# A change to a kernel

A Trainium2 kernel in Tile. Each change is traced through the code before it is run; then its result is given, and at the end why.

## The inputs

From the reference program:

~~~python
D_MODEL = 1024
BATCH = 1
SEQ = 1024
DEPTH = 2
DEC_BATCH = 8
DEC_SEQ = 4
PAST_LEN = 4096
PAGE_SIZE = 128
HEAD_DIM = 128
N_DIL_HEADS = 4
DIL_GROUPS = ((128, 1), (512, 4), (2048, 16))
N_GROUPS = len(DIL_GROUPS)
DIL_SPAN = 128
ATT_WIDTH = N_DIL_HEADS * HEAD_DIM
N_CROSS_HEADS = 4
CROSS_WIDTH = N_CROSS_HEADS * HEAD_DIM
N_MEM = 256
ROT_DIM = HEAD_DIM // 4
ROPE_THETA = 500000.0
S5_WIDTH = ATT_WIDTH
S5_GROUP = 16
S5_GROUPS = S5_WIDTH // S5_GROUP
S5_STATE = 64
D_FF = 2816
CONV_W = 3
BLOCK = 128
EPS = 1e-6
NEG = -1e30
N_A_LAYERS = (DEPTH + 1) // 2
N_B_LAYERS = DEPTH // 2
QKV_WIDTH = 3 * N_GROUPS * ATT_WIDTH
IN_A = QKV_WIDTH + CROSS_WIDTH
IN_B = S5_WIDTH + CROSS_WIDTH
MIX_OUT = ATT_WIDTH + CROSS_WIDTH
SCALE = HEAD_DIM ** -0.5
kernel_name = 'dilated_s5_hybrid_decode_step'
~~~

The reference program's inputs, by name, type and shape:

~~~text
x_prompt: float32 [1, 1024, 1024]
x_sample: float32 [8, 4, 1024]
cache_win0_kv: float32 [1, 8, 128, 2, 4, 128]
cache_win1_kv: float32 [1, 8, 512, 2, 4, 128]
cache_win2_kv: float32 [1, 8, 2048, 2, 4, 128]
cache_mem_kv: float32 [2, 8, 256, 2, 4, 128]
state_s5: float32 [1, 8, 2, 32, 64]
state_ffn_conv: float32 [2, 8, 2, 5632]
mem_prompt: float32 [1, 256, 1024]
g_mix: float32 [2, 1024]
g_ffn: float32 [2, 1024]
w_in_a: float32 [1, 1024, 5120]
g_q_dil: float32 [1, 3, 128]
g_k_dil: float32 [1, 3, 128]
w_in_b: float32 [1, 1024, 1024]
s5_lam_re: float32 [1, 32, 64]
s5_lam_im: float32 [1, 32, 64]
s5_log_dt: float32 [1, 32]
s5_b_re: float32 [1, 32, 64, 16]
s5_b_im: float32 [1, 32, 64, 16]
s5_c_re: float32 [1, 32, 16, 64]
s5_c_im: float32 [1, 32, 16, 64]
s5_d: float32 [1, 32, 16]
w_glu: float32 [1, 512, 512]
b_glu: float32 [1, 512]
g_mem: float32 [2, 1024]
w_mem_kv: float32 [2, 1024, 1024]
g_q_cross: float32 [2, 128]
g_k_cross: float32 [2, 128]
w_out: float32 [2, 1024, 1024]
w_up: float32 [2, 1024, 5632]
conv_w: float32 [2, 3, 5632]
conv_b: float32 [2, 5632]
w_down: float32 [2, 2816, 1024]
~~~

## The kernel

This version passes the check below. Parts that the changes do not touch are left out, as marked.

~~~python
import math
from collections import deque
from contextlib import ExitStack
import numpy as np
import concourse.bass as bass
import concourse.tile as tile
from concourse import mybir
F32 = mybir.dt.float32
F32R = mybir.dt.float32r
I32 = mybir.dt.int32
AF = mybir.ActivationFunctionType
ALU = mybir.AluOpType
AX = mybir.AxisListType
P = 128
D = 1024
NPR = 1024
# ... lines 17 to 86 left out
def token_order(g):
    r = GROUPS[g][1]
    n = np.arange(NPR)
    l = NPR // r
    return ((n % l) * r + n // l).reshape(8, P)
class Meter:
# ... lines 93 to 106 left out
    def ready(self, aps, eng="tensor"):
        t = 0.0
        for ap in aps:
            lo, hi = self.span(ap)
            for a, b, w, e in self.written.get(ap.tensor.name, ()):
                if a < hi and b > lo:
                    t = max(t, w + (0.2 if e != eng else 0.12 if eng == "vector" else 0.06))
# ... lines 114 to 130 left out
    def note(self, eng, op, args, kw):
# ... lines 132 to 135 left out
        n = out.free_size()
        src = next((a for a in ins if a.free_size() >= n), out)
        start = max(self.t[eng], self.ready(ins, eng), *(self.used.get(o.tensor.name, 0.0) if o.space == bass.MemoryType.PSUM else 0.0 for o in outs))
        if op == "dma_start":
            if out.space != bass.MemoryType.DRAM:
                start = max(start, self.t["tensor"] - 4.0)
            self.t[eng] = start + (0.6 if eng == "gpsimd" else 0.05)
            self.dma[eng] = max(self.dma.get(eng, 0.0), self.t[eng] + 1.6) + n * out.ap[0][1] * 4 / 350e3
            end = self.dma[eng] + 0.2
        else:
            if eng == "tensor":
                wide = ins[0].dtype == F32
                turn = op == "transpose"
                cost = 0.107 if turn else max(n * 4 / 2400 + 0.008, 0.107) + 0.03 if wide else max(n / 2400, 0.025) + 0.0025
            elif eng == "scalar":
                vecs = sum(hasattr(kw.get(x), "tensor") for x in ("scale", "bias", "accum_out"))
                cost = (0.051 if src.space == bass.MemoryType.PSUM else 0.094) + n * 0.833e-3 + 0.0935 * vecs
            elif eng == "gpsimd":
# ... lines 154 to 159 left out
            end = self.t[eng] = start + cost
        for o in outs:
            lo, hi = self.span(o)
            w = self.written.setdefault(o.tensor.name, [])
            w[:] = [x for x in w if not (lo <= x[0] and x[1] <= hi)] + [(lo, hi, end, eng if op != "dma_start" else "dma")]
# ... lines 165 to 179 left out
class Lane:
# ... lines 181 to 195 left out
    def side(self):
        return self.has(DVE) or self.has(ACT) or self.has(POOL)
DVE, ACT, POOL, WAIT = "vector", "scalar", "gpsimd", "wait"
class Kernel:
    def __init__(self, ctx, tc, I, O, dbg=None):
        self.m = Meter(tc.nc)
        self.tc, self.nc, self.I, self.O = tc, self.m, I, O
        self.cp = ctx.enter_context(tc.tile_pool(name="cp", bufs=1))
        self.sb = ctx.enter_context(tc.tile_pool(name="sb", bufs=1))
        self.dr = ctx.enter_context(tc.tile_pool(name="dr", bufs=1, space=bass.MemoryType.DRAM))
# ... lines 206 to 225 left out
    def S(self, shape=(P, 256), dt=F32):
        return self._t("S", shape, dt, 14)
# ... lines 228 to 231 left out
    def pm(self, shape=(P, 512), hold=False):
        self.uid += 1
        if self.idle and self.m.bank_free("d", PD) < self.m.bank_free("m", PM):
            t = self.psd.tile(list(shape), F32, tag="d", name=f"pd{self.uid}")
            self.m.bank("d", PD, t, hold)
        else:
            t = self.psm.tile(list(shape), F32, tag="m", name=f"pm{self.uid}")
            self.m.bank("m", PM, t, hold)
        return t
# ... lines 241 to 290 left out
    def until(self, done):
        self.idle = True
        while not done():
            self.pump(True)
        self.idle = False
# ... lines 296 to 309 left out
        self.nc.scalar.copy(out=hi, in_=raw)
        self.wlate[i] = raw
        self.wsp[i] = (hi, lo)
    def wlow(self, i, eng=None):
        hi, lo = self.wsp[i]
        (eng or self.nc.vector).tensor_tensor(out=lo, in0=self.wlate.pop(i), in1=hi.bitcast(F32), op=ALU.subtract)
# ... lines 316 to 322 left out
    def wneed(self, i, eng=None):
# ... lines 324 to 339 left out
        mm(ps, wh, ah, start=start, stop=False, **kw)
        mm(ps, wh, al, start=False, stop=False, **kw)
        mm(ps, wl, ah, start=False, stop=stop, **kw)
# ... lines 343 to 361 left out
        ps = self.dense(kt, lambda k: (hi[:, k, :], lo[:, k, :]), aat, cgs, along)
        self.pump()
        return ps
    def rstd_small(self, ssq, shape, inv_n, n=P):
# ... lines 366 to 369 left out
        stt = nc.vector.scalar_tensor_tensor
# ... lines 371 to 388 left out
        self.ident = self.c("ident")
# ... lines 390 to 397 left out
        ps = self.pm()
# ... lines 399 to 453 left out
        for hf in range(2):
# ... lines 455 to 546 left out
    def x_turn(self):
# ... lines 548 to 550 left out
        for i in range(9):
# ... lines 552 to 555 left out
            for hf in range(2):
# ... lines 557 to 560 left out
                dst = self.xa[hf][:, :, r0:r0 + n]
# ... lines 562 to 629 left out
        self.nc.scalar.copy(out=hi, in_=src)
# ... lines 631 to 677 left out
    def norm_group(self, i, sq, g, keep):
# ... lines 679 to 682 left out
        pt, rs, dgs = self.pm((P, 3, 64), True), self.T((P, 3)), []
# ... lines 684 to 703 left out
        for k in range(10):
# ... lines 705 to 718 left out
            if k >= 2:
                eng = nc.vector if self.m.t["vector"] + 1.0 < self.m.t["gpsimd"] else nc.gpsimd
# ... lines 721 to 755 left out
    def cross_evac(self, l, h, ps, q, qs, sqs):
        nc = self.nc
        sq = [self.S((P, 256)) for _ in range(4)]
        sv = [None] * 8
        for i, (c0, n) in enumerate(CG):
            n = min(n, NPR - c0)
# ... lines 762 to 773 left out
        ps = self.pm((P, 8, 64))
# ... lines 775 to 780 left out
    def cross_p(self, h, b0, q, a, done, kmt, kv, dst):
# ... lines 782 to 786 left out
        for st in range(b0, b0 + 5):
            ps = self.pm(hold=True)
            if st < b0 + 4:
                nc.tensor.matmul(ps[:, :256], q[:, st * P:(st + 1) * P], kmt[:, h, :], start=True, stop=True)
            if st > b0:
                for kb in range(2):
                    nc.tensor.matmul(ps[:, 256:384], kv[kb][:, h * P:(h + 1) * P], t[:, kb, :], start=kb == 0, stop=kb == 1)
            if st < b0 + 4:
# ... lines 795 to 799 left out
            if st < b0 + 4:
                w = self.S((P, 256))
                nc.scalar.activation(out=w, in_=ps[:, :256], func=AF.Exp, scale=a[:, st:st + 1], bias=nb, accum_out=sm)
            if st > b0:
                nc.scalar.copy(out=q[:, (st - 1) * P:st * P], in_=ps[:, 256:384])
            self.m.let_go(ps)
            if st < b0 + 4:
# ... lines 807 to 811 left out
                for kb in range(2):
                    self.nc.tensor.transpose(p2[:, 0, kb * P:(kb + 1) * P], w[:, kb * P:(kb + 1) * P], self.ident)
                yield ACT, p2
                t = self.S((P, 2, P))
# ... lines 816 to 822 stand in the diff
        ps = self.pm((P, 8, 64))
        for h in range(4):
            nc.tensor.matmul(ps[h * 32:(h + 1) * 32, 0, :], sqs[:, h, :], self.c("ones", 0, 64), start=True, stop=True)
        rs = self.rstd_small(ps[:, 0, 0:1], (P, 1), 1.0 / HD)
# ... lines 827 to 837 left out
        def half(e):
            for s in range(2):
                fetch(e, s)
            for b in range(e, NB, ways):
# ... lines 842 to 844 left out
                for kb in range(2):
                    pk = self.pm((P, 4, P), True)
                    for h in range(4):
                        self.nc.tensor.transpose(pk[:, h, :], k[:, kb, h, :], self.ident)
# ... lines 849 to 864 left out
                w = self.S((P, 256))
# ... lines 866 to 869 left out
                for kb in range(2):
                    self.nc.tensor.transpose(p2[:, 0, kb * P:(kb + 1) * P], w[:, kb * P:(kb + 1) * P], self.ident)
                yield ACT, p2
                t = self.S((P, 2, P))
# ... lines 874 to 876 left out
                po = self.pm(hold=True)
                for h in range(4):
                    for kb in range(2):
                        nc.tensor.matmul(po[h * 32:(h + 1) * 32, :P], t[:, kb, h * 32:(h + 1) * 32], v[:, kb, h, :], start=kb == 0, stop=kb == 1)
                if b + ways < NB:
                    fetch(b + ways, 1)
                yield DVE, po
                nc.vector.tensor_tensor(out=o, in0=po[:, :P], in1=o, op=ALU.add)
                self.m.let_go(po)
# ... lines 886 to 898 left out
        yield o
        po = self.pm((P, 4, P))
        self.nc.tensor.transpose(po[:, 0, :], o, self.ident)
# ... lines 902 to 908 stand in the diff
            self.lanes[lanes[n % len(lanes)]].append(self.cross_p(hd, b0, *cq[hd], kmt, kv, xo[hd]))
    def rope(self, x, nb, n, cos, sin):
        nc = self.nc
        xv = x[:, :, 0:32].rearrange("p b (h f) -> p b h f", h=2)
        t1, t2 = self.S((P, nb, 2, 16))[:n], self.S((P, nb, 2, 16))[:n]
        cb = cos.unsqueeze(2).to_broadcast([n, nb, 2, 16])
# ... lines 915 to 917 left out
        nc.vector.tensor_tensor(out=xv[:, :, 0, :], in0=t1[:, :, 0, :], in1=t2[:, :, 0, :], op=ALU.subtract)
# ... lines 919 to 927 left out
    def to_win(self, g, h, s, t):
        nc = self.nc
        o = self.O[f"p_win{g}"][0, 0, :, s, h, :]
# ... lines 931 to 938 left out
    def attn(self, g, h, f, rt, gb):
        nc = self.nc
        cos, sin = rt[:, 0], rt[:, 1]
        def load(fm, t, hf):
            ps = self.pm((P, 4, P))
            for i in range(4):
                self.nc.tensor.transpose(ps[:, i, :], fm[:, (hf * 4 + i) * P:(hf * 4 + i + 1) * P], self.ident)
            nc.scalar.copy(out=t[:, hf * 4:hf * 4 + 4, :], in_=ps)
        def normed(ts, gain):
            ss = self.T((P, 2, 8))
            for s, t in enumerate(ts):
                for hf in range(2):
                    yield t[:, hf * 4:hf * 4 + 4, :]
                    for i in range(hf * 4, hf * 4 + 4):
# ... lines 953 to 955 left out
            for s, t in enumerate(ts):
# ... lines 957 to 961 left out
        def turn(t, d, hf):
            ps = self.pm((P, 4, P))
            for i in range(4):
                self.nc.tensor.transpose(ps[:, i, :], t[:, hf * 4 + i, :], self.ident)
            nc.scalar.copy(out=d[:, hf * 512:(hf + 1) * 512], in_=ps)
        toks = []
        for s in range(3):
# ... lines 969 to 971 left out
            for hf in range(2):
                yield f[s]
                load(f[s], t, hf)
# ... lines 975 to 982 left out
        for t in (qt, kt):
            d = self.B((P, NPR))
            for hf in range(2):
                yield t
                turn(t, d, hf)
# ... lines 988 to 991 left out
    def scores(self, g, h, part, qT, kT, vt):
# ... lines 993 to 995 left out
        og = self.og[g][h]
        yield qT, kT
        for j in (part, part + 2):
            blocks = [(e, 2 * j + e, 0 if two(2 * j + e) else P) for e in range(2)]
            s, o = self.pm((P, 2, 256), True), self.S((P, 2, 130))
# ... lines 1001 to 1004 left out
            nb, w = self.T((P, 2)), [self.S((P, 256)) for _ in range(2)]
# ... lines 1006 to 1014 left out
            p2, t = self.pm((P, 2, 2, P), True), [self.S((P, 2, P)) for _ in range(2)]
            for e, i, lo in blocks:
                for kb in range(lo // P, 2):
                    self.nc.tensor.transpose(p2[:, e, kb, :], w[e][:, kb * P:(kb + 1) * P], self.ident)
# ... lines 1019 to 1024 left out
            po = self.pm((P, 4, P), True)
            for e, i, lo in blocks:
                for kb in range(lo // P, 2):
                    nc.tensor.matmul(po[:, e, :], t[e][:, kb, :], vt[:, i - 1 + kb, :], start=kb == lo // P, stop=kb == 1)
            yield ACT, po
# ... lines 1030 to 1042 stand in the diff
        x01, x2 = self.B((P, 2, 4, 130)), self.B((P, 4, 130))
        for g, t in ((0, x01[:, 0]), (1, x01[:, 1]), (2, x2)):
            self.nc.sync.dma_start(out=t, in_=self.og[g][h].rearrange("(b p) x -> p b x", p=P)[:, i * 4:i * 4 + 4])
        return x01, x2
    def combine_head(self, h, halves=(0, 1)):
        while self.scored[h] < 6:
            yield WAIT
        for i in halves:
            x01, x2 = self.combine_load(h, i)
# ... lines 1052 to 1058 stand in the diff
        while j and self.sw_done < 12:
            yield WAIT
        t = self.L((P, 2, 2, NT), F32R) if j else self.A((P, 2, 2, NT))
        self.mix.append(t)
        self.lanes[8].append(self.swa_final(j, t))
        for h in range(2 * j, 2 * j + 2):
            while self.scored[h] < 8:
                yield WAIT
            r = self.B((P, NPR))
            self.nc.sync.dma_start(out=r, in_=self.xm[h])
            yield from self.split(r, t[:, 0, h % 2, :NPR], t[:, 1, h % 2, :NPR])
        self.mixed = j + 1
    def split(self, src, hi, lo):
        yield ACT, src
        self.nc.scalar.copy(out=hi, in_=src)
        yield DVE, hi
        eng = self.nc.vector if self.m.t["vector"] < self.m.t["gpsimd"] + 1.0 else self.nc.gpsimd
        eng.tensor_tensor(out=lo, in0=src, in1=hi.bitcast(F32), op=ALU.subtract)
    def combine(self, row, x01, x2):
# ... lines 1078 to 1081 left out
        tt = nc.vector.tensor_tensor
        tt(out=mx, in0=xs[0][:, :, 128], in1=xs[1][:, :, 128], op=ALU.max)
        tt(out=mx, in0=mx, in1=xs[2][:, :, 128], op=ALU.max)
        for g in range(3):
            tt(out=f[:, g, :], in0=xs[g][:, :, 128], in1=mx, op=ALU.subtract)
# ... lines 1087 to 1091 left out
        tt(out=den, in0=fs[:, 0, :], in1=fs[:, 1, :], op=ALU.add)
        tt(out=den, in0=den, in1=fs[:, 2, :], op=ALU.add)
        nc.vector.reciprocal(out=rc, in_=den)
        tt(out=f, in0=f, in1=rc.unsqueeze(1).to_broadcast([P, 3, 4]), op=ALU.mult)
        yield DVE
        for g in range(3):
            x = xs[g][:, :, 0:P]
            nc.gpsimd.tensor_tensor(out=x, in0=x, in1=f[:, g, :].unsqueeze(2).to_broadcast([P, 4, P]), op=ALU.mult)
# ... lines 1100 to 1104 left out
        ps = self.pm((P, 4, P), True)
        for h in range(4):
            self.nc.tensor.transpose(ps[:, h, :], y[:, h, 0:P], self.ident)
        yield ACT, ps
        nc.scalar.copy(out=row, in_=ps)
# ... lines 1110 to 1120 left out
    def swa_prep(self, g, h, sm, gb):
# ... lines 1122 to 1126 left out
        ps = self.pm((P, 4, P))
        st, sv = self.S((NSM, 2, P)), self.M((NSM, P))
        for s in range(3):
            self.nc.tensor.transpose(ps[:NSM, s, :], sm[:, s, :], self.ident)
        nc.scalar.copy(out=st, in_=ps[:NSM, 0:2, :])
        nc.scalar.copy(out=sv, in_=ps[:NSM, 2, :])
# ... lines 1133 to 1154 left out
    def swa(self, g, h):
# ... lines 1156 to 1198 left out
        for idx, (s, ci) in enumerate(order):
# ... lines 1200 to 1203 left out
            if s == 1 and ci == 0:
# ... lines 1205 to 1207 left out
                mo, so = self.sw_m[:, x0:x1], self.sw_s[:, x0:x1]
# ... lines 1209 to 1236 left out
    def swa_final(self, j, dst):
# ... lines 1238 to 1241 left out
        ps = self.pm((P, 4, P))
        self.nc.tensor.transpose(ps[:8, 0, :], self.sw_m[:, j * 8:j * 8 + 8], self.ident)
        self.nc.tensor.transpose(ps[:8, 1, :], self.sw_s[:, j * 8:j * 8 + 8], self.ident)
        mt, stt = self.M((8, P)), self.M((8, P))
        nc.scalar.copy(out=mt, in_=ps[:8, 0, :])
        nc.scalar.copy(out=stt, in_=ps[:8, 1, :])
# ... lines 1248 to 1261 left out
        ps = self.pm()
# ... lines 1263 to 1269 left out
        ps = self.pm((P, 8, 64))
# ... lines 1271 to 1280 left out
    def exp_exact(self, out, x, z):
        nc = self.nc
        ts, stt = nc.vector.tensor_scalar, nc.vector.scalar_tensor_tensor
        xc, n, r, p = z(), z(), z(), z()
        ts(out=xc, in0=x, scalar1=-87.0, scalar2=88.0, op0=ALU.max, op1=ALU.min)
        ts(out=n, in0=xc, scalar1=1.0 / math.log(2.0), scalar2=12582912.0, op0=ALU.mult, op1=ALU.add)
        ts(out=n, in0=n, scalar1=-12582912.0, scalar2=None, op0=ALU.add)
        stt(out=r, in0=n, scalar=-0.693359375, in1=xc, op0=ALU.mult, op1=ALU.add)
        stt(out=r, in0=n, scalar=2.12194440e-4, in1=r, op0=ALU.mult, op1=ALU.add)
        ts(out=p, in0=r, scalar1=1.0 / 40320, scalar2=None, op0=ALU.mult)
        yield DVE
        for f in (5040, 720, 120, 24, 6, 2, 1):
            stt(out=p, in0=p, scalar=1.0 / f, in1=r, op0=ALU.add, op1=ALU.mult)
        yield DVE
        b = self.T((P, 16), I32)
        ts(out=b, in0=n, scalar1=127.0, scalar2=8388608.0, op0=ALU.add, op1=ALU.mult)
        stt(out=out, in0=p, scalar=1.0, in1=b.bitcast(F32), op0=ALU.add, op1=ALU.mult)
    def sin_of(self, out, th, turn, z):
        nc = self.nc
        ts, stt = nc.vector.tensor_scalar, nc.vector.scalar_tensor_tensor
        n, m, r = z(), z(), z()
        ts(out=n, in0=th, scalar1=1.0 / (2 * math.pi), scalar2=turn, op0=ALU.mult, op1=ALU.add)
        ts(out=n, in0=n, scalar1=12582912.0, scalar2=None, op0=ALU.add)
        ts(out=n, in0=n, scalar1=-12582912.0, scalar2=None, op0=ALU.add)
# ... lines 1305 to 1307 left out
        stt(out=r, in0=n, scalar=-c1, in1=th, op0=ALU.mult, op1=ALU.add)
        stt(out=r, in0=n, scalar=-c2, in1=r, op0=ALU.mult, op1=ALU.add)
        stt(out=r, in0=n, scalar=-c3, in1=r, op0=ALU.mult, op1=ALU.add)
        ts(out=r, in0=r, scalar1=2 * math.pi * turn, scalar2=None, op0=ALU.add)
        ts(out=r, in0=r, scalar1=-3.1415925, scalar2=3.1415925, op0=ALU.max, op1=ALU.min)
        nc.scalar.activation(out=out, in_=r, func=AF.Sin)
    def s5_phases(self, mag, co, si):
        nc = self.nc
        tt = nc.vector.tensor_tensor
# ... lines 1317 to 1321 left out
        f, s1, s2 = self.S((P, 16, 8)), self.S((P, 16, 8)), self.S((P, 16, 8))
# ... lines 1323 to 1330 left out
        def times(ro, io, r, i, r1, i1, n):
            r1, i1 = (t.unsqueeze(2).to_broadcast([P, 16, n]) for t in (r1, i1))
# ... lines 1333 to 1335 left out
            tt(out=u, in0=u, in1=v, op=ALU.subtract)
# ... lines 1337 to 1362 left out
    def s5_rot(self, a, b):
        tt = self.nc.gpsimd.tensor_tensor
        for i in range(16):
            yield POOL, a[0], a[1], b[0], b[1]
            o, t = self.S((P, 2, 8, 16)), self.S((P, 2, 8, 16))
            ar, ai = (a[j][:, i, 0:8].unsqueeze(2).to_broadcast([P, 8, 16]) for j in range(2))
            xr, xi = (b[j][:, i, 0:16].unsqueeze(1).to_broadcast([P, 8, 16]) for j in range(2))
            tt(out=o[:, 0], in0=ar, in1=xr, op=ALU.mult)
            tt(out=t[:, 0], in0=ai, in1=xi, op=ALU.mult)
            yield POOL
            tt(out=o[:, 1], in0=ar, in1=xi, op=ALU.mult)
            tt(out=t[:, 1], in0=ai, in1=xr, op=ALU.mult)
            yield POOL
# ... lines 1376 to 1381 stand in the diff
        self.d_win = self.dr.tile([P, 16, 2, P], F32, name="d_win")
        self.d_rot = self.dr.tile([P, 16, 2, P], F32, name="d_rot")
        self.d_cl = self.dr.tile([P, 16, 2, P], F32, name="d_cl")
        self.d_t = self.dr.tile([P, 32, P], F32, name="d_t")
        d_ks = self.dr.tile([16, 32, P], F32, name="d_ks")
        zt = [self.S((P, 16, 16)) for _ in range(2)]
# ... lines 1388 to 1391 left out
        rows = self.S((16, 2, P))
# ... lines 1393 to 1397 left out
        bre, bim = self.S((P, 16, 16)), self.S((P, 16, 16))
        nc.gpsimd.dma_start(out=bre, in_=I["s5_b_re"][0].rearrange("(i e) p c -> (e p) i c", e=2))
        nc.gpsimd.dma_start(out=bim, in_=I["s5_b_im"][0].rearrange("(i e) p c -> (e p) i c", e=2))
        cn = [self.S((P, 2, P)) for _ in range(2)]
        for ri, nm in enumerate(("s5_c_re", "s5_c_im")):
            v = I[nm][0].rearrange("(f i e) c p -> f e i c p", f=2, e=2)
            for f in range(2):
                for e in range(2):
                    nc.gpsimd.dma_start(out=cn[ri][:, f, e * 64:(e + 1) * 64], in_=v[f, e])
        zero = self.M()
        nc.gpsimd.memset(zero, 0.0)
        nc.gpsimd.dma_start(out=self.d_t, in_=zero.unsqueeze(1).to_broadcast([P, 32, P]))
        yield DVE, ldt
        nc.vector.tensor_copy(out=ldr.rearrange("i (e p) -> i e p", e=2), in_=ldt.unsqueeze(2).to_broadcast([16, 2, 64]))
        yield (rows, ldr, drow, *cn)
        ps = self.pm()
        for j in range(3):
            self.nc.tensor.transpose(ps[:, j * 16:(j + 1) * 16], rows[:, j, :] if j < 2 else ldr, self.ident[:16, :16])
        self.nc.tensor.transpose(ps[:16, 64:96], drow, self.ident[:32, :32])
# ... lines 1417 to 1422 left out
        for j in range(4):
            self.nc.tensor.transpose(pc[:, j, :], cn[j // 2][:, j % 2, :], self.ident)
        bc = self.B((P, 4, 16, 16))
        cre, cim, bbr, bbi = (bc[:, j] for j in range(4))
        nc.scalar.copy(out=cre.rearrange("p i c -> p (i c)"), in_=pc[:, 0:2, :].rearrange("p a b -> p (a b)"))
        nc.scalar.copy(out=cim.rearrange("p i c -> p (i c)"), in_=pc[:, 2:4, :].rearrange("p a b -> p (a b)"))
# ... lines 1429 to 1432 left out
        tt(out=xr, in0=ar, in1=dt, op=ALU.mult)
        tt(out=th, in0=ai, in1=dt, op=ALU.mult)
# ... lines 1435 to 1441 left out
        pwr, pwi = self.S((P, 16, 9)), self.S((P, 16, 9))
# ... lines 1443 to 1445 left out
        tt(out=lr, in0=mag, in1=co, op=ALU.mult)
        tt(out=li, in0=mag, in1=si, op=ALU.mult)
        t1, t2, den, fr, fi, x1 = (z() for _ in range(6))
        tt(out=t1, in0=ar, in1=ar, op=ALU.mult)
        tt(out=t2, in0=ai, in1=ai, op=ALU.mult)
        tt(out=den, in0=t1, in1=t2, op=ALU.add)
        nc.vector.reciprocal(out=den, in_=den)
        ts(out=x1, in0=lr, scalar1=-1.0, scalar2=None, op0=ALU.add)
        tt(out=t1, in0=x1, in1=ar, op=ALU.mult)
        tt(out=t2, in0=li, in1=ai, op=ALU.mult)
        tt(out=t1, in0=t1, in1=t2, op=ALU.add)
        tt(out=fr, in0=t1, in1=den, op=ALU.mult)
        tt(out=t1, in0=li, in1=ar, op=ALU.mult)
        tt(out=t2, in0=x1, in1=ai, op=ALU.mult)
        tt(out=t1, in0=t1, in1=t2, op=ALU.subtract)
        tt(out=fi, in0=t1, in1=den, op=ALU.mult)
        yield DVE
        a, b = z(), z()
        for k in range(2, 9):
# ... lines 1465 to 1468 left out
            tt(out=pwr[:, :, k], in0=a, in1=b, op=ALU.subtract)
# ... lines 1470 to 1477 left out
        ts(out=lm[:, 0, 1, :], in0=pwi[:, :, 4], scalar1=-1.0, scalar2=None, op0=ALU.mult)
        t3 = self.S((P, 16, 16))
        frb, fib = (f.unsqueeze(2).to_broadcast([P, 16, 16]) for f in (fr, fi))
        tt(out=bbr, in0=bre, in1=frb, op=ALU.mult)
        tt(out=t3, in0=bim, in1=fib, op=ALU.mult)
        tt(out=bbr, in0=bbr, in1=t3, op=ALU.subtract)
        tt(out=bbi, in0=bim, in1=frb, op=ALU.mult)
# ... lines 1485 to 1490 stand in the diff
               in1=dT[:, hf * 16:(hf + 1) * 16].unsqueeze(2).to_broadcast([16, 16, 16]), op=ALU.mult)
        prv = [self.S((P, 16, 8)) for _ in range(2)]
        for tau in range(8):
# ... lines 1494 to 1516 stand in the diff
                sl = slice(e * 64, e * 64 + 64)
                for w in range(2):
                    i = q * 2 + w
                    for ri, bb in enumerate((bbr, bbi)):
                        nc.tensor.matmul(ps[:16, w, :], bb[sl, i, :], cl[w][ri][sl, 0:8, :], start=ri == 0, stop=ri == 1)
                ks = self.S((16, 2, P))
                nc.scalar.copy(out=ks, in_=ps[:16, 0:2, :])
                dv = dd[q // 4].rearrange("c (i e) x -> c e i x", e=2)[:, e, (q % 4) * 2:(q % 4) * 2 + 2, :]
                tt(out=ks[:, :, 0:16], in0=ks[:, :, 0:16], in1=dv, op=ALU.add)
                nc.gpsimd.dma_start(out=d_ks.rearrange("c (i e) x -> c e i x", e=2)[:, e, q * 2:q * 2 + 2, :], in_=ks)
                yield
# ... lines 1528 to 1553 stand in the diff
        self.s5r = self.S((P, 2, 16, 8))
        bt = self.s5b
        nc.gpsimd.memset(bt[:, :, :, 8:17], 0.0)
        for hf in range(2):
            r = self.B((16, D))
            nc.sync.dma_start(out=r, in_=I["state_s5"][0].rearrange("b r g p -> (b r) (g p)")[:, hf * D:(hf + 1) * D])
            yield r
            ps = self.pm((P, 32, 16))
            for i in range(8):
                self.nc.tensor.transpose(ps[:, i, :], r[:, i * P:(i + 1) * P], self.ident[:16, :16])
            nc.vector.tensor_copy(out=bt[:, :, hf * 8:hf * 8 + 8, 0:8], in_=ps[:, 0:8, :].rearrange("p i (b r) -> p r i b", r=2))
    def s5_u_evac(self, m, i, ps):
# ... lines 1566 to 1571 left out
        n = min(n, NPR - c0)
        src = ps[:, :n].rearrange("p (c t) -> p c t", t=8)
        dst = up[:, :, c0 // 8:(c0 + n) // 8].rearrange("p t c -> p c t")
        if i == 1:
            nc.vector.tensor_copy(out=dst, in_=src)
        else:
            nc.scalar.copy(out=dst, in_=src)
# ... lines 1579 to 1584 stand in the diff
        nc.sync.dma_start(out=self.d_u[m * P:(m + 1) * P, :, 16:144], in_=up)
        nc.sync.dma_start(out=self.d_u[m * P:(m + 1) * P, :, 0:16], in_=us)
        uv = self.d_u.rearrange("(g c) t x -> t c g x", c=16)
        win, rot = self.B((P, 4, 2, P)), self.B((P, 4, 2, P))
        nc.sync.dma_start(out=win, in_=self.d_win[:, m * 4:m * 4 + 4])
        nc.sync.dma_start(out=rot, in_=self.d_rot[:, m * 4:m * 4 + 4])
        for tau in range(8):
            nc.sync.dma_start(out=self.s5u[tau * 16:(tau + 1) * 16, m * 8:m * 8 + 8], in_=uv[tau][:, m * 8:m * 8 + 8])
        self.lanes[0].append(self.s5_states(m, win, rot))
    def s5_states(self, m, win, rot):
        nc = self.nc
        tt = nc.vector.tensor_tensor
# ... lines 1597 to 1602 left out
        for i in range(i0, i1):
            ps = self.pm((P, 2, 256))
            for e in range(2):
                for ri in range(2):
                    nc.tensor.matmul(ps[e * 64:(e + 1) * 64, ri, :136], win[:, i - i0, ri, e * 64:(e + 1) * 64], u[:, 2 * i + e, 8:144], start=True, stop=True)
# ... lines 1608 to 1612 left out
        wr, wi = (rot[:, :, j, :].unsqueeze(1).to_broadcast([P, 2, 4, P]) for j in range(2))
        t = self.B((P, 2, 4, P))
        for back in range(2):
# ... lines 1616 to 1619 left out
            tt(out=x[:, 0], in0=x[:, 0], in1=t[:, 1], op=ALU.subtract if back else ALU.add)
            tt(out=x[:, 1], in0=x[:, 1], in1=t[:, 0], op=ALU.add if back else ALU.subtract)
            yield DVE
            if not back:
                for ri in range(2):
                    for i in range(i0, i1):
                        y = bt[:, ri, i, 17:145]
                        nc.vector.tensor_tensor_scan(out=y, data0=self.rho[:, i:i + 1].to_broadcast([P, P]), data1=y, initial=0.0, op0=ALU.mult, op1=ALU.add)
        del t, rot, x, wr, wi
        self.lanes[2].append(self.s5_out(m, tl, cl))
    def s5_out(self, m, tl, cl):
# ... lines 1631 to 1635 left out
        for j in range(0, 4, 2):
            ps = [self.pm((P, 2, 256)) for _ in range(2)]
            for w in range(2):
                for e in range(2):
                    nc.tensor.matmul(ps[e][:, w, :144], tl[:, (j + w) * 2 + e, :], ye[:, e, j + w, :], start=True, stop=False)
                for ri in range(2):
                    for e in range(2):
                        sl = slice(e * 64, e * 64 + 64)
                        nc.tensor.matmul(ps[e][:, w, :144], cl[sl, j + w, ri, :], bt[sl, ri, m * 4 + j + w, 0:144], start=False, stop=ri == 1)
            for e in range(2):
                nc.scalar.copy(out=ye[:, e, j:j + 2, :], in_=ps[e][:, :, :144])
            yield y[:, j * 2:j * 2 + 4]
# ... lines 1648 to 1654 stand in the diff
        tt = nc.vector.tensor_tensor
        bt, sr = self.s5b, self.s5r
        while self.s5_done < 4:
            yield WAIT
        sf = self.S((P, 16, 8, 2))
        sfv = sf.rearrange("p i b r -> p r i b")
        for o in range(2):
            yield DVE
            t = self.S((P, 2, 16, 8))
            tt(out=t, in0=bt[:, :, :, 0:8], in1=self.lmat[:, o].unsqueeze(3).to_broadcast([P, 2, 16, 8]), op=ALU.mult)
# ... lines 1665 to 1669 left out
        self.s5u = self.s5b = self.s5r = None
        yield fin
        ps = self.pm((P, 4, P))
# ... lines 1673 to 1679 stand in the diff
                yield sf
                ps = self.pm((P, 4, P))
# ... lines 1682 to 1688 stand in the diff
        self.nc.sync.dma_start(out=y[:, NPR:].rearrange("p (t b) -> p t b", t=4), in_=self.d_y[m * P:(m + 1) * P, 0:4, 0:8])
        return y
    def glu_in(self):
# ... lines 1692 to 1699 left out
    def glu(self):
        nc = self.nc
        self.until(lambda: self.s5_done == 5 and self.s5b is None)
        yh, yl = self.yhl
        mh, ml = self.L((P, 4, NT), F32R), self.L((P, 4, NT), F32R)
        for m in range(4):
# ... lines 1706 to 1711 left out
            for lo, hi, t in ((0, NPR, 8), (NPR, NT, 4)):
# ... lines 1713 to 1716 left out
                nc.vector.scalar_tensor_tensor(out=ls, in0=src, scalar=0.5, in1=hs.bitcast(F32), op0=ALU.mult, op1=ALU.subtract)
# ... lines 1718 to 1726 left out
    def cross_gather(self, xo, l):
# ... lines 1728 to 1730 left out
        ts = deque()
        for h in range(5):
            if h < 4:
                t = self.B()
                self.nc.sync.dma_start(out=t, in_=xo[h])
                ts.append(t)
            if h:
# ... lines 1738 to 1742 left out
                yield from self.split(ts.popleft(), x[:, 0, (h - 1) % 2, :], x[:, 1, (h - 1) % 2, :])
                self.gathered = h
        self.crossed = 10
    def cross_rows(self, k):
        self.until(lambda: self.gathered > k)
        x = self.xhl[k // 2]
        return x[:, 0, k % 2, :], x[:, 1, k % 2, :]
    def conv(self, ct, i, ps, out):
        nc = self.nc
        w = [self.cw[:, j, ct:ct + 1] for j in range(4)]
        stt = nc.vector.scalar_tensor_tensor
        ident = AF.Identity
        if i == 0:
            nc.scalar.activation(out=out[:, 0:352], in_=ps[:, 0:352], func=ident, scale=w[2], bias=w[3])
            stt(out=out[:, 1:352], in0=ps[:, 0:351], scalar=w[1], in1=out[:, 1:352], op0=ALU.mult, op1=ALU.add)
            stt(out=out[:, 2:352], in0=ps[:, 0:350], scalar=w[0], in1=out[:, 2:352], op0=ALU.mult, op1=ALU.add)
# ... lines 1759 to 1761 left out
        nc.scalar.activation(out=o, in_=ps[:, 2:2 + n], func=ident, scale=w[2], bias=w[3])
        stt(out=o, in0=ps[:, 1:1 + n], scalar=w[1], in1=o, op0=ALU.mult, op1=ALU.add)
        stt(out=o, in0=ps[:, 0:n], scalar=w[0], in1=o, op0=ALU.mult, op1=ALU.add)
# ... lines 1765 to 1769 left out
        nc.scalar.copy(out=ext[:, :, 2:6], in_=ps[:, 322:354].rearrange("p (b t) -> p b t", t=4))
        nc.scalar.copy(out=st[:, 16:18], in_=ps[:, 320:322])
        nc.vector.tensor_copy(out=ext[:, :, 0:2], in_=sv)
        nc.vector.tensor_copy(out=sv, in_=ext[:, :, 4:6])
        o = out[:, NPR:].rearrange("p (b t) -> p b t", t=4)
        nc.vector.tensor_scalar(out=o, in0=ext[:, :, 2:6], scalar1=w[2], scalar2=w[3], op0=ALU.mult, op1=ALU.add)
        stt(out=o, in0=ext[:, :, 1:5], scalar=w[1], in1=o, op0=ALU.mult, op1=ALU.add)
        stt(out=o, in0=ext[:, :, 0:4], scalar=w[0], in1=o, op0=ALU.mult, op1=ALU.add)
    def conv_load(self, l):
        nc, I = self.nc, self.I
        rows = [self.S((44, 2, P)) for _ in range(2)]
# ... lines 1781 to 1783 left out
        self.cw, self.cst = self.S((P, 4, 44)), self.B((P, 44, 18))
        sv = I["state_ffn_conv"][l].rearrange("b j c -> (b j) c")
        def load(q):
            r = self.B((16, D))
            n = min(8, 44 - q * 8)
            nc.gpsimd.dma_start(out=r[:, :n * P], in_=sv[:, q * D:q * D + n * P])
# ... lines 1790 to 1792 left out
        ps = self.pm()
        for j in range(4):
            self.nc.tensor.transpose(ps[:, j * 44:(j + 1) * 44], rows[j // 2][:, j % 2, :], self.ident[:44, :44])
        del rows
        nc.scalar.copy(out=self.cw.rearrange("p a b -> p (a b)"), in_=ps[:, :176])
        for q in range(6):
# ... lines 1799 to 1802 left out
            for i in range(n):
                self.nc.tensor.transpose(ps[:, i, :], r[:, i * P:(i + 1) * P], self.ident[:16, :16])
            nc.vector.tensor_copy(out=self.cst[:, q * 8:q * 8 + n, 0:16], in_=ps[:, :n, :])
    def conv_store(self, l):
        nc = self.nc
        so = self.O["s_conv"][l].rearrange("b j c -> (b j) c")
        for q, last in ((0, 7), (3, 9), (1, 15), (4, 17), (2, 21), (5, 21)):
# ... lines 1810 to 1813 left out
            for hf in range((n + 3) // 4):
                yield
                ps = self.pm((P, 4, P), True)
                for i in range(4):
                    self.nc.tensor.transpose(ps[:18, i, :], self.cst[:, q * 8 + hf * 4 + i, :], self.ident)
                yield ACT, ps
# ... lines 1820 to 1827 stand in the diff
        w = [self.cw[:, j, ct:ct + 1] for j in range(4)]
        stt = nc.vector.scalar_tensor_tensor
        ext = self.T((P, 8, 6))
        st = self.cst[:, ct, :]
        sv = st[:, 0:16].rearrange("p (b j) -> p b j", j=2)
        nc.scalar.activation(out=out, in_=u, func=AF.Identity, scale=w[2], bias=w[3])
        nc.scalar.copy(out=ext[:, :, 2:6], in_=u[:, NPR:].rearrange("p (b t) -> p b t", t=4))
        nc.scalar.copy(out=ext[:, :, 0:2], in_=sv)
        nc.scalar.copy(out=st[:, 16:18], in_=u[:, NPR - 2:NPR])
        nc.scalar.copy(out=sv, in_=ext[:, :, 4:6])
        yield
        stt(out=out[:, 1:NPR], in0=u[:, 0:NPR - 1], scalar=w[1], in1=out[:, 1:NPR], op0=ALU.mult, op1=ALU.add)
        o = out[:, NPR:].rearrange("p (b t) -> p b t", t=4)
        stt(out=o, in0=ext[:, :, 1:5], scalar=w[1], in1=o, op0=ALU.mult, op1=ALU.add)
        yield
        stt(out=out[:, 2:NPR], in0=u[:, 0:NPR - 2], scalar=w[0], in1=out[:, 2:NPR], op0=ALU.mult, op1=ALU.add)
        stt(out=o, in0=ext[:, :, 0:4], scalar=w[0], in1=o, op0=ALU.mult, op1=ALU.add)
# ... lines 1845 to 1851 left out
    def up_moving(self):
        nc, y = self.nc, self.x
        tt = nc.vector.tensor_tensor
# ... lines 1855 to 1857 left out
        for step in ("a0", "a1 p0", "a2 p1", "a3 p2", "b0 p3", "b1", "b2", "b3"):
            for w in step.split():
                k = int(w[1])
                u, v = y[k], y[k + 4]
                if w[0] == "a":
                    tt(out=u[:, R], in0=u[:, R], in1=u[:, L], op=ALU.subtract)
                    tt(out=v[:, R], in0=v[:, R], in1=u[:, R], op=ALU.subtract)
                    nc.scalar.copy(out=t1[:, 0, k, :], in_=u[:, R])
                    nc.scalar.copy(out=t2[:, 0, k, :], in_=v[:, R])
                elif w[0] == "p":
                    nc.gpsimd.tensor_tensor(out=u[:, L], in0=v[:, R], in1=u[:, L], op=ALU.subtract)
                    nc.gpsimd.tensor_tensor(out=v[:, L], in0=v[:, L], in1=v[:, R], op=ALU.subtract)
                else:
                    tt(out=t1[:, 1, k, :], in0=u[:, R], in1=t1[:, 0, k, :].bitcast(F32), op=ALU.subtract)
                    tt(out=t2[:, 1, k, :], in0=v[:, R], in1=t2[:, 0, k, :].bitcast(F32), op=ALU.subtract)
# ... lines 1873 to 1879 left out
    def up_weights(self, l):
        nc = self.nc
        tt = nc.vector.tensor_tensor
        for ht in range(PLAIN, NHT):
            a, b = (self.uraw.pop((ht, s)) for s in range(2))
            a11, a12, a21, a22 = a[:, 0:4], a[:, 4:8], b[:, 0:4], b[:, 4:8]
            for j in range(7):
                if j == 1:
                    ss = self.B((P, 2, 4, P))
                    tt(out=ss[:, 0], in0=a21, in1=a22, op=ALU.add)
                    tt(out=ss[:, 1], in0=ss[:, 0], in1=a11, op=ALU.subtract)
                if j == 3:
                    tt(out=a21, in0=a11, in1=a21, op=ALU.subtract)
                if j == 6:
                    tt(out=a12, in0=a12, in1=ss[:, 1], op=ALU.subtract)
# ... lines 1895 to 1897 left out
                tt(out=o[:, 1], in0=src, in1=o[:, 0].bitcast(F32), op=ALU.subtract)
# ... lines 1899 to 1939 left out
        tt = nc.vector.tensor_tensor
# ... lines 1941 to 2124 left out
    def store_group(self, i):
        nc = self.nc
        for j in range(3):
            r0, n = self.x_rows(3 * i + j)
            o = self.B((P, D))
            for hf in range(2):
# ... lines 2131 to 2135 left out
                dst = o[:n, hf * 512:(hf + 1) * 512]
# ... lines 2137 to 2146 left out
    def plan(self):
        I, W = self.I, self.wplan
# ... lines 2149 to 2191 left out
    def plan_bulk(self):
        I, O = self.I, self.O
# ... lines 2194 to 2200 left out
    def run(self):
# ... lines 2202 to 2207 left out
        self.og = [[self.dr.tile([NPR, 130], F32, name=f"og{g}_{h}") for h in range(4)] for g in range(3)]
        self.xm = [self.dr.tile([P, NPR], F32, name=f"xm{h}") for h in range(4)]
# ... lines 2210 to 2218 left out
        def h(k):
            self.until(lambda: self.h0n > k)
# ... lines 2221 to 2224 left out
        for n in range(12):
            hd, g = n // 3, n % 3
            self.until(lambda: all(len(x) <= n for x, n in zip(self.lanes, (1, 2, 3, 1))))
            for x in CROSS_AT.get(n, ()):
                ps = self.dense_w(8, h)
                q, a, done = self.B((P, NPR)), self.T((P, 8)), []
# ... lines 2231 to 2249 left out
            for s in range(3):
                ps = self.dense_w(8, h)
                t = self.B((P, NPR))
                for i, (c0, n) in enumerate(CG):
                    n = min(n, NPR - c0)
# ... lines 2255 to 2271 left out
        def rows(k):
            if k < 2:
                self.until(lambda: self.mixed and self.sw_split)
# ... lines 2275 to 2278 left out
        self.until(lambda: self.mixed == 2 and self.sw_split == 2)
        self.lanes[0].append(self.conv_load(0))
        m1 = self.mix[1]
        self.mix = None
        self.finish(lambda k: (m1[:, 0, k, :], m1[:, 1, k, :]), lambda k: self.g_ffn(0, k), keep=True)
# ... lines 2284 to 2289 stand in the diff
        self.s5_done, self.up = 0, [None] * 4
        h = self.norm_dense(CG, self.s5_u_evac)
        self.x = [None] * 8
# ... lines 2293 to 2299 left out
        for hd in range(4):
# ... lines 2301 to 2304 left out
            q, a, done = self.B((P, NPR)), self.T((P, 8)), []
# ... lines 2306 to 2324 left out
        self.until(lambda: self.gathered > 1)
# ... lines 2326 to 2338 left out
_OUTS = [('y_prompt', (1, 1024, 1024)), ('y_sample', (8, 4, 1024)), ('p_win0', (1, 1, 128, 2, 4, 128)),
         ('p_win1', (1, 1, 512, 2, 4, 128)), ('p_win2', (1, 1, 1024, 2, 4, 128)), ('p_mem', (2, 1, 256, 2, 4, 128)),
         ('p_s5', (1, 1, 2, 32, 64)), ('p_conv', (2, 1, 2, 5632)), ('s_win0', (1, 8, 128, 2, 4, 128)),
         ('s_win1', (1, 8, 512, 2, 4, 128)), ('s_win2', (1, 8, 2048, 2, 4, 128)), ('s_s5', (1, 8, 2, 32, 64)),
# ... lines 2343 to 2359 left out
~~~

## The check

Each version is built for the chip and then run in the instruction-level simulator with its race detector on. The run must end, and the outputs must be finite and agree with the reference within bounds. A version can fail by a data race, a semaphore race, a deadlock, NaN or inf, wrong values, a read of memory that it has not written, or a refusal by the build. The simulator fills memory that was never written with NaN and refuses most reads of bytes that still belong to an earlier tile. Tile gives a tile its slot at its first write; tiles of one tag take their slots in the order in which the code first writes them, while other ready work may be reordered; a deadlock over slots is found when the kernel is built.

## Change 1, to the kernel above

~~~diff
--- before.py
+++ after.py
@@ -816,7 +816,7 @@
                 nc.scalar.copy(out=t, in_=p2[:, 0, :])
                 self.m.let_go(p2)
                 yield t
-        nc.gpsimd.dma_start(out=dst[:, b0 * P:(b0 + 4) * P], in_=q[:, b0 * P:(b0 + 4) * P])
+        nc.scalar.dma_start(out=dst[:, b0 * P:(b0 + 4) * P], in_=q[:, b0 * P:(b0 + 4) * P])
         self.crossed += 1
     def cross_s(self, l, qs, sqs, dst, ring_of, lane=None):
         nc = self.nc
@@ -902,7 +902,7 @@
         o2 = self.M()
         nc.scalar.copy(out=o2, in_=po[:, 0, :])
         for h in range(4):
-            nc.gpsimd.dma_start(out=dst[h][:, NPR:], in_=o2[:, h * 32:(h + 1) * 32])
+            nc.scalar.dma_start(out=dst[h][:, NPR:], in_=o2[:, h * 32:(h + 1) * 32])
         self.crossed += 1
     def cross_heads(self, lanes, heads, cq, kmt, kv, xo):
         for n, (hd, b0) in enumerate((hd, b0) for hd in heads for b0 in (0, 4)):
@@ -1030,13 +1030,13 @@
             nc.scalar.copy(out=o[:, :, 0:P], in_=po[:, 0:2, :])
             self.m.let_go(po)
             if g == 0:
-                nc.gpsimd.dma_start(out=og.rearrange("(b p) x -> p b x", p=P)[:, 2 * j:2 * j + 2, :], in_=o)
+                nc.scalar.dma_start(out=og.rearrange("(b p) x -> p b x", p=P)[:, 2 * j:2 * j + 2, :], in_=o)
             elif g == 1:
-                nc.gpsimd.dma_start(out=og.rearrange("(e p r) x -> r p e x", p=P, r=4)[j], in_=o)
+                nc.scalar.dma_start(out=og.rearrange("(e p r) x -> r p e x", p=P, r=4)[j], in_=o)
             else:
                 v = og.rearrange("(l j e r) x -> r j l e x", j=4, e=2, r=2)
                 for r in range(2):
-                    nc.gpsimd.dma_start(out=v[r, j], in_=o[r * 64:(r + 1) * 64])
+                    nc.scalar.dma_start(out=v[r, j], in_=o[r * 64:(r + 1) * 64])
             del t, o
         self.scored[h] += 1
     def combine_load(self, h, i):
@@ -1052,7 +1052,7 @@
             row = self.B((P, 512))
             yield DVE, x01, x2
             yield from self.combine(row, x01, x2)
-            self.nc.gpsimd.dma_start(out=self.xm[h][:, i * 512:(i + 1) * 512], in_=row)
+            self.nc.scalar.dma_start(out=self.xm[h][:, i * 512:(i + 1) * 512], in_=row)
             del x01, x2, row
             self.scored[h] += 1
     def mix_gather(self, j):
@@ -1376,6 +1376,7 @@
             tt(out=o[:, 0], in0=o[:, 0], in1=t[:, 0], op=ALU.subtract)
             tt(out=o[:, 1], in0=o[:, 1], in1=t[:, 1], op=ALU.add)
             self.nc.gpsimd.dma_start(out=self.d_rot[:, i], in_=o.rearrange("p r a b -> p r (a b)"))
+        self.s5_ready += 1
     def s5_prep(self):
         nc, I = self.nc, self.I
         tt, ts, stt = nc.vector.tensor_tensor, nc.vector.tensor_scalar, nc.vector.scalar_tensor_tensor
@@ -1485,6 +1486,8 @@
         tt(out=t3, in0=bre, in1=fib, op=ALU.mult)
         tt(out=bbi, in0=bbi, in1=t3, op=ALU.add)
         yield DVE
+        nci, pt = t3, nc.gpsimd.tensor_tensor
+        ts(out=nci, in0=cim, scalar1=-1.0, scalar2=None, op0=ALU.mult)
         dd = [self.S((16, 16, 16)) for _ in range(2)]
         for hf in range(2):
             tt(out=dd[hf], in0=self.ident[:16, :16].unsqueeze(1).to_broadcast([16, 16, 16]),
@@ -1494,23 +1497,43 @@
             nc.vector.tensor_copy(out=prv[0][:, :, tau], in_=pwr[:, :, 7 - tau])
             nc.vector.tensor_copy(out=prv[1][:, :, tau], in_=pwi[:, :, 7 - tau])
         yield DVE
+        for i in range(16):
+            yield POOL
+            br_, bi_ = (c[:, i].unsqueeze(1).to_broadcast([P, 8, 16]) for c in (bbr, bbi))
+            pr_, pi_ = (c[:, i].unsqueeze(2).to_broadcast([P, 8, 16]) for c in prv)
+            t, o = self.S((P, 8, 16)), self.S((P, 2, 8, 16))
+            pt(out=o[:, 0], in0=br_, in1=pr_, op=ALU.mult)
+            pt(out=t, in0=bi_, in1=pi_, op=ALU.mult)
+            pt(out=o[:, 0], in0=o[:, 0], in1=t, op=ALU.subtract)
+            yield POOL
+            pt(out=t, in0=br_, in1=pi_, op=ALU.mult)
+            pt(out=o[:, 1], in0=bi_, in1=pr_, op=ALU.mult)
+            pt(out=o[:, 1], in0=o[:, 1], in1=t, op=ALU.add)
+            yield o
+            ps = self.pm((P, 4, P))
+            for ri in range(2):
+                self.nc.tensor.transpose(ps[:, ri, :], o[:, ri].rearrange("p t c -> p (t c)"), self.ident)
+            w = self.S((P, 2, P))
+            nc.scalar.copy(out=w, in_=ps[:, 0:2, :])
+            nc.gpsimd.dma_start(out=self.d_win[:, i], in_=w)
+            yield
         for q in range(8):
             cl = []
             for i in (2 * q, 2 * q + 1):
-                cr_, ci_ = (c[:, i].unsqueeze(1).to_broadcast([P, 9, 16]) for c in (cre, cim))
+                cr_, ci_, ni_ = (c[:, i].unsqueeze(1).to_broadcast([P, 9, 16]) for c in (cre, cim, nci))
                 pr_, pi_ = (c[:, i].unsqueeze(2).to_broadcast([P, 9, 16]) for c in (pwr, pwi))
                 t, o = self.S((P, 9, 16)), [self.S((P, 9, 16)) for _ in range(2)]
-                tt(out=o[0], in0=cr_, in1=pr_, op=ALU.mult)
-                tt(out=t, in0=ci_, in1=pi_, op=ALU.mult)
-                tt(out=o[0], in0=o[0], in1=t, op=ALU.subtract)
-                yield DVE
-                tt(out=t, in0=cr_, in1=pi_, op=ALU.mult)
-                tt(out=o[1], in0=ci_, in1=pr_, op=ALU.mult)
-                stt(out=o[1], in0=o[1], scalar=-1.0, in1=t, op0=ALU.mult, op1=ALU.subtract)
+                pt(out=o[0], in0=cr_, in1=pr_, op=ALU.mult)
+                pt(out=t, in0=ci_, in1=pi_, op=ALU.mult)
+                pt(out=o[0], in0=o[0], in1=t, op=ALU.subtract)
+                yield POOL
+                pt(out=t, in0=cr_, in1=pi_, op=ALU.mult)
+                pt(out=o[1], in0=ni_, in1=pr_, op=ALU.mult)
+                pt(out=o[1], in0=o[1], in1=t, op=ALU.subtract)
                 for ri in range(2):
                     nc.gpsimd.dma_start(out=self.d_cl[:, i, ri], in_=o[ri][:, 1:, :].rearrange("p k c -> p (k c)"))
                 cl.append(o)
-                yield DVE
+                yield POOL
             yield tuple(t for o in cl for t in o)
             for e in range(2):
                 ps = self.pm((P, 4, P))
@@ -1528,26 +1551,7 @@
         for q in range(8):
             nc.gpsimd.dma_start(out=self.d_t[q * 16:(q + 1) * 16, :, q * 16:], in_=d_ks[:, :, 0:P - q * 16])
         yield
-        for i in range(16):
-            yield DVE
-            br_, bi_ = (c[:, i].unsqueeze(1).to_broadcast([P, 8, 16]) for c in (bbr, bbi))
-            pr_, pi_ = (c[:, i].unsqueeze(2).to_broadcast([P, 8, 16]) for c in prv)
-            t, o = self.S((P, 8, 16)), self.S((P, 2, 8, 16))
-            tt(out=o[:, 0], in0=br_, in1=pr_, op=ALU.mult)
-            tt(out=t, in0=bi_, in1=pi_, op=ALU.mult)
-            tt(out=o[:, 0], in0=o[:, 0], in1=t, op=ALU.subtract)
-            yield DVE
-            tt(out=t, in0=br_, in1=pi_, op=ALU.mult)
-            tt(out=o[:, 1], in0=bi_, in1=pr_, op=ALU.mult)
-            tt(out=o[:, 1], in0=o[:, 1], in1=t, op=ALU.add)
-            yield o
-            ps = self.pm((P, 4, P))
-            for ri in range(2):
-                self.nc.tensor.transpose(ps[:, ri, :], o[:, ri].rearrange("p t c -> p (t c)"), self.ident)
-            w = self.S((P, 2, P))
-            nc.scalar.copy(out=w, in_=ps[:, 0:2, :])
-            nc.gpsimd.dma_start(out=self.d_win[:, i], in_=w)
-            yield
+        self.s5_ready += 1
     def s5_init(self):
         nc, I = self.nc, self.I
         self.s5u, self.s5b = self.L((P, 32, 144)), self.L((P, 2, 16, 145))
@@ -1579,6 +1583,7 @@
         if i < 2:
             return
         self.up[m] = None
+        self.until(lambda: self.s5_ready == 2)
         src = ps[:, 320:352].rearrange("p (b t) -> p b t", t=4)
         nc.vector.tensor_copy(out=us[:, 0:4, 0:8].rearrange("p t b -> p b t"), in_=src)
         nc.vector.tensor_copy(out=us[:, 4:8, 8:16].rearrange("p t b -> p b t"), in_=src)
@@ -1648,7 +1653,7 @@
         nc.scalar.activation(out=y, in_=y, func=AF.Gelu_apprx_tanh)
         yv = self.d_y.rearrange("(g c) t x -> t c g x", c=16)
         for tau in range(8):
-            nc.gpsimd.dma_start(out=yv[tau][:, m * 8:m * 8 + 8, :], in_=y[tau * 16:(tau + 1) * 16])
+            nc.scalar.dma_start(out=yv[tau][:, m * 8:m * 8 + 8, :], in_=y[tau * 16:(tau + 1) * 16])
         self.s5_done += 1
     def s5_final(self):
         nc = self.nc
@@ -1673,7 +1678,7 @@
         self.nc.tensor.transpose(ps[:32, 0, :], fin, self.ident)
         po = self.M((32, P))
         nc.scalar.copy(out=po, in_=ps[:32, 0, :])
-        nc.gpsimd.dma_start(out=self.O["p_s5"][0, 0].rearrange("r (i e) p -> (r i) (e p)", e=2), in_=po)
+        nc.scalar.dma_start(out=self.O["p_s5"][0, 0].rearrange("r (i e) p -> (r i) (e p)", e=2), in_=po)
         for hf in range(2):
             so = self.B((16, 8, P))
             for q in range(2):
@@ -1682,7 +1687,7 @@
                 for w in range(4):
                     self.nc.tensor.transpose(ps[:16, w, :], sf[:, hf * 8 + q * 4 + w].rearrange("p b r -> p (b r)"), self.ident)
                 nc.scalar.copy(out=so[:, q * 4:q * 4 + 4, :], in_=ps[:16])
-            nc.gpsimd.dma_start(out=self.O["s_s5"][0].rearrange("b r g p -> (b r) (g p)")[:, hf * D:(hf + 1) * D], in_=so.rearrange("p a b -> p (a b)"))
+            nc.scalar.dma_start(out=self.O["s_s5"][0].rearrange("b r g p -> (b r) (g p)")[:, hf * D:(hf + 1) * D], in_=so.rearrange("p a b -> p (a b)"))
     def y_load(self, m):
         y = self.B()
         self.nc.sync.dma_start(out=y[:, :NPR].rearrange("p (t c) -> p t c", t=8), in_=self.d_y[m * P:(m + 1) * P, :, 16:144])
@@ -1820,8 +1825,8 @@
                 nc.scalar.copy(out=r[:, hf * 4:hf * 4 + 4, :], in_=ps[:18])
                 self.m.let_go(ps)
             rv = r.rearrange("p a b -> p (a b)")
-            nc.gpsimd.dma_start(out=so[:, q * D:q * D + n * P], in_=rv[0:16, :n * P])
-            nc.gpsimd.dma_start(out=self.O["p_conv"][l, 0, :, q * D:q * D + n * P], in_=rv[16:18, :n * P])
+            nc.scalar.dma_start(out=so[:, q * D:q * D + n * P], in_=rv[0:16, :n * P])
+            nc.scalar.dma_start(out=self.O["p_conv"][l, 0, :, q * D:q * D + n * P], in_=rv[16:18, :n * P])
         self.cst = None
     def conv_sb(self, ct, u, out):
         nc = self.nc
@@ -2284,6 +2289,7 @@
         del m1
         self.bulk_on = True
         self.drain(0)
+        self.s5_ready = 0
         self.ffn(0, self.s5_prep())
         self.lanes[0].append(self.s5_init())
         self.lanes[0].step()
~~~

### Trace

1. Inventory, in diff order.
- `cross_p`, `cross_s`: output DMAs to `dst` move from `nc.gpsimd` to `nc.scalar`; slices unchanged.
- `scores`: the stores of `o` into `og` move to `nc.scalar`.
- `combine_head`: the store of `row` into `self.xm[h]` moves.
- `s5_rot`: ends with `self.s5_ready += 1`.
- `s5_prep`: `nci` reuses tile `t3` (tag S) and `pt` names the GpSimd `tensor_tensor`; the 16-trip `d_win` loop moves ahead of the `q` loop and onto GpSimd; the `cl` products go to GpSimd; the end adds 1 to `s5_ready`.
- `s5_u_evac`: an `until` on `s5_ready == 2` before the last reads of `ps`.
- `s5_out`, `s5_final`, `conv_store`: stores move to `nc.scalar`.
- `run`: `self.s5_ready = 0` before `ffn(0, self.s5_prep())`.

2. Are the moved DMAs legal on the ACT queue? The Trainium skill's DMA page ties casts and accumulation to GpSimd, while plain copies may come from SP or ACT. In `scores` the source `o` is `self.S((P, 2, 130))`, default `F32`, and `og` tiles are `F32`; `row` and `xm` are `F32`; `q`, `o2` and `r` come from the same kind of pools. No transpose or accumulation appears. Sizes: `og` for g==0 has 128 x 2 runs of 130 elements; `y` has 16 partitions x 8 runs of 144. Nothing approaches 65,535 descriptors per engine.

3. Does moving queues lose an order? Readers such as `combine_load` issue on `nc.sync` and were already on another queue than the writers. `og`, `xm` and the like are tiles of the DRAM pool, so accesses are tracked, and code order is kept by `while self.scored[h] < 6`, with `self.scored[h] += 1` still after the stores. In `glu`, `y_load` reads `d_y` after `until(lambda: self.s5_done == 5 ...)`; the increment still follows the eight stores. `conv_store` and `s5_final` write outputs in disjoint slices. The generated semaphores, not queue order, carry these dependencies.

4. Could an ACT-queue DMA wait on something behind it in the ACT stream? For `row`, the producer is `nc.scalar.copy(out=row, in_=ps)`, emitted earlier; for `o`, the last producer is likewise an ACT copy. Each producer precedes its DMA in code, so the wait points backwards. The meter handles the new queue too: `self.dma.get(eng, 0.0)` has a default.

5. `nci`: is anything still reading `t3` as the old product? Its last reader is `tt(out=bbi, in0=bbi, in1=t3, op=ALU.add)`, immediately before on DVE. The new write `ts(out=nci, in0=cim, scalar1=-1.0, ...)` covers all of (P,16,16), `cim` being `bc[:, 1]` of the same shape. It is a tracked write-after-read, and all of `nci` is written before the `q` loop reads `nci[:, i]`.

6. Values. Before: `o[1] = -(ci*pr) - cr*pi`. After: `o[1] = (-ci)*pr`, then minus `t = cr*pi`. These are equal. The `d_win` arithmetic has the same operands and operations with `pt` for `tt`.

7. GpSimd operands. `bbr`, `bbi`, `cre`, `cim` are slices of the SBUF tile `bc`; `prv`, `pwr`, `pwi`, `nci` are S tiles; `t`, `o` too. No PSUM operand exists; the PSUM evacuation remains `nc.scalar.copy(out=w, in_=ps[:, 0:2, :])`. Broadcast inputs with mult, subtract and add already appear in `s5_rot` on that engine. Chained GpSimd instructions read what the preceding one wrote, which is a tracked dependency; the `tt` on DVE for `prv` precedes in code and is a tracked cross-engine dependency.

8. Moved loop: inputs on its first trip. `prv[0][:, :, tau]` and `prv[1]` are filled for tau 0..7 just above; `bbr` and `bbi` are finished. Trips 0, 8 and 15 write `d_win[:, 0]`, `[:, 8]` and `[:, 15]`, covering all 16. Names `t`, `o`, `w`, `ps` are reassigned before use in the `q` loop. No removed line carried a wait for others.

9. S slots: 14. Does `nci` living longer overfill the tag? Old `q` loop: `pwr`, `pwi`, `prv` x2, `dd` x2 = 6, plus four `cl` tiles and one `t` = 11. New `d_win` loop: `pwr`, `pwi`, `prv` x2, `dd` x2, `nci` = 7, plus `t`, `o`, `w` = 10. New `q` loop: `prv` is dead, so `pwr`, `pwi`, `dd` x2, `nci` = 5, plus 5 = 10. The prep generator's peak falls by one across these loops. What other lanes hold is partly unseen, so a full total cannot be formed.

10. Can `until` spin for ever? `s5_rot` adds 1 after trip 15 and `s5_prep` adds 1 at its end: 2 in total, from 0 set before the generator is created. Neither printed body yields `WAIT`. The line that enqueues `s5_rot` is left out.

11. `until` inside an evacuation callback: `h(k)` and `rows(k)` similarly call `until` while the main program builds a dense product. `ps` for i==2 is read after the pumping, so one accumulator bank is held longer while `idle` allows tag "d" tiles. The reads of `ps` are plain DVE copies whose data do not depend on the pumped work, so no cyclic data dependency shows. The values of `PD` and `PM` are not printed.

12. The new wait's purpose: `nc.sync.dma_start(out=win, in_=self.d_win[...])` and the `rot` load follow it in code, so all 16 slices of both DRAM tiles are written earlier in code. `d_cl` and `d_t`, written before `s5_ready` reaches 2, are likewise ahead of `s5_out`.

13. Weighing. No data, legality or order fault appears. The riskiest new access is the read of `d_win` and `d_rot` now that their GpSimd work may finish later; `self.until(lambda: self.s5_ready == 2)` closes it. The remaining danger is a slot deadlock from lanes that overlap differently, which the printed lines do not show. The forecast is a pass.

Verdict before the run: it passes the check (chance of passing: 79 in 100).

### Result

The version passed the check.

## Why change 1 passed

A near version produced NaN or inf:

~~~text
NonfiniteError: d_win_18271 has 98304 nan elements, 75%
~~~

From that version to this one (the hunks that bear on the fault; one other is left out):

~~~diff
--- before.py
+++ after.py
@@ -1377,4 +1377,5 @@
             tt(out=o[:, 1], in0=o[:, 1], in1=t[:, 1], op=ALU.add)
             self.nc.gpsimd.dma_start(out=self.d_rot[:, i], in_=o.rearrange("p r a b -> p r (a b)"))
+        self.s5_ready += 1
     def s5_prep(self):
         nc, I = self.nc, self.I
@@ -1497,4 +1498,24 @@
             nc.vector.tensor_copy(out=prv[1][:, :, tau], in_=pwi[:, :, 7 - tau])
         yield DVE
+        for i in range(16):
+            yield POOL
+            br_, bi_ = (c[:, i].unsqueeze(1).to_broadcast([P, 8, 16]) for c in (bbr, bbi))
+            pr_, pi_ = (c[:, i].unsqueeze(2).to_broadcast([P, 8, 16]) for c in prv)
+            t, o = self.S((P, 8, 16)), self.S((P, 2, 8, 16))
+            pt(out=o[:, 0], in0=br_, in1=pr_, op=ALU.mult)
+            pt(out=t, in0=bi_, in1=pi_, op=ALU.mult)
+            pt(out=o[:, 0], in0=o[:, 0], in1=t, op=ALU.subtract)
+            yield POOL
+            pt(out=t, in0=br_, in1=pi_, op=ALU.mult)
+            pt(out=o[:, 1], in0=bi_, in1=pr_, op=ALU.mult)
+            pt(out=o[:, 1], in0=o[:, 1], in1=t, op=ALU.add)
+            yield o
+            ps = self.pm((P, 4, P))
+            for ri in range(2):
+                self.nc.tensor.transpose(ps[:, ri, :], o[:, ri].rearrange("p t c -> p (t c)"), self.ident)
+            w = self.S((P, 2, P))
+            nc.scalar.copy(out=w, in_=ps[:, 0:2, :])
+            nc.gpsimd.dma_start(out=self.d_win[:, i], in_=w)
+            yield
         for q in range(8):
             cl = []
@@ -1531,24 +1552,5 @@
             nc.gpsimd.dma_start(out=self.d_t[q * 16:(q + 1) * 16, :, q * 16:], in_=d_ks[:, :, 0:P - q * 16])
         yield
-        for i in range(16):
-            yield POOL
-            br_, bi_ = (c[:, i].unsqueeze(1).to_broadcast([P, 8, 16]) for c in (bbr, bbi))
-            pr_, pi_ = (c[:, i].unsqueeze(2).to_broadcast([P, 8, 16]) for c in prv)
-            t, o = self.S((P, 8, 16)), self.S((P, 2, 8, 16))
-            pt(out=o[:, 0], in0=br_, in1=pr_, op=ALU.mult)
-            pt(out=t, in0=bi_, in1=pi_, op=ALU.mult)
-            pt(out=o[:, 0], in0=o[:, 0], in1=t, op=ALU.subtract)
-            yield POOL
-            pt(out=t, in0=br_, in1=pi_, op=ALU.mult)
-            pt(out=o[:, 1], in0=bi_, in1=pr_, op=ALU.mult)
-            pt(out=o[:, 1], in0=o[:, 1], in1=t, op=ALU.add)
-            yield o
-            ps = self.pm((P, 4, P))
-            for ri in range(2):
-                self.nc.tensor.transpose(ps[:, ri, :], o[:, ri].rearrange("p t c -> p (t c)"), self.ident)
-            w = self.S((P, 2, P))
-            nc.scalar.copy(out=w, in_=ps[:, 0:2, :])
-            nc.gpsimd.dma_start(out=self.d_win[:, i], in_=w)
-            yield
+        self.s5_ready += 1
     def s5_init(self):
         nc, I = self.nc, self.I
@@ -1582,4 +1584,5 @@
             return
         self.up[m] = None
+        self.until(lambda: self.s5_ready == 2)
         src = ps[:, 320:352].rearrange("p (b t) -> p b t", t=4)
         nc.vector.tensor_copy(out=us[:, 0:4, 0:8].rearrange("p t b -> p b t"), in_=src)
@@ -2287,4 +2290,5 @@
         self.bulk_on = True
         self.drain(0)
+        self.s5_ready = 0
         self.ffn(0, self.s5_prep())
         self.lanes[0].append(self.s5_init())
~~~

The weak place is the pair of loads in `s5_u_evac`, `out=win, in_=self.d_win[:, m * 4:m * 4 + 4]` and its `d_rot` twin. Their contents come from lanes that the host interleaves. Tile tracks accesses as they are emitted, so a load emitted ahead of its store has no producer to wait for. `self.until(lambda: self.s5_ready == 2)` keeps it right: it pumps until `s5_rot` and `s5_prep` have both emitted their last store, and only then emits the loads. The rule comes from the code and from how Tile records dependencies.

The near version lacks the counter and the gate, and emits its `d_win` loop last in `s5_prep`. Its message names `d_win`. One load covers 128 x 4 x 2 x 128 = 131072 elements and one `i` slice 32768, so 98304 NaN is exactly three of four slices. Likely the load was emitted after one slice's store and before the other three; the message gives no `m`.

The kernel before the change has the same loads and no gate. It relied on `s5_prep`, with its products on DVE, being emitted early enough. Moving the loop forward emits its stores earlier within `s5_prep`, but only the gate guarantees the order. No run of the gate alone, without the moved loop, is shown.

On a chip. No chip run of this version is shown, and a pass in the simulator leaves that open.

The trace in hindsight. Step 12 decided it: the loads follow the wait in code, after all 16 slices of both tiles.

Step 13 calls the loads of `d_win` and `d_rot` a new access, but the kernel before the change already has them. It also misplaces the danger in "now that their GpSimd work may finish later": late completion is covered by Tile's tracked dependency, and the danger is a store emitted after the load.

Step 7 names the wrong instruction for `prv`: it is filled by `nc.vector.tensor_copy`, not by `tt`. The tracked DVE-to-GpSimd dependency that the step draws from it still holds.

Step 9 is a partial count: it omits the S tile `ks`, and "`prv` is dead" assumes release at last use, which the printed lines do not show. Step 10 leaves open where `s5_rot` is queued, and step 11 the values of `PD` and `PM`. The pass settles that this build meets no slot deadlock and that the gate terminates.

To carry over. When work that fills a DRAM tile is slowed or reordered across host-scheduled lanes, check that a gate makes every store be emitted before the load, since Tile cannot order a load against a store not yet emitted.
